# A change to a kernel

A Trainium2 kernel in raw Bass. Each change is traced through the code before it is run; then its result is given, and at the end why.

## The inputs

From the reference program:

~~~python
D_MODEL = 1024
BATCH = 1
SEQ = 256
DEPTH = 2
D_FF = 2816
GDN_HEADS = 8
GDN_DK = 128
GDN_DV = 128
CONV_K = 4
CHUNK = 64
MLA_HEADS = 8
Q_LORA = 384
KV_LORA = 256
QK_NOPE = 128
QK_ROPE = 64
V_HEAD = 128
ROPE_THETA = 10000.0
Q_BLOCK = 128
EPS = 1e-6
N_MOD = 9
GDN_QK = GDN_HEADS * GDN_DK
GDN_V = GDN_HEADS * GDN_DV
GDN_CONV_C = 2 * GDN_QK + GDN_V
MLA_QK = QK_NOPE + QK_ROPE
IN_SIZES = (GDN_CONV_C, GDN_V, GDN_HEADS, GDN_HEADS, Q_LORA, KV_LORA, QK_ROPE, D_MODEL, D_MODEL)
N_IN = GDN_CONV_C + GDN_V + 2 * GDN_HEADS + Q_LORA + KV_LORA + QK_ROPE + 2 * D_MODEL
GRID_W = 64
CTX_LEN = 256
N_MIXERS = 3
SSD_D_INNER = 2 * D_MODEL
SSD_HEAD_DIM = 64
SSD_N_HEADS = SSD_D_INNER // SSD_HEAD_DIM
SSD_N_GROUPS = 4
SSD_D_STATE = 128
SSD_CONV_W = 5
SSD_CHUNK = 128
SSD_GN = SSD_N_GROUPS * SSD_D_STATE
SSD_CONV_DIM = SSD_D_INNER + 2 * SSD_GN
SSD_IN_DIM = SSD_D_INNER + SSD_CONV_DIM + 2 * SSD_N_HEADS
POOL_WINDOWS = (2, 4, 8, 16)
POOL_GROUPS = 4
HY_ORDER = 2
def setup_inputs(seed=0):
    out = dict(first_inputs(seed))
    for name, value in second_inputs(seed + 1).items():
        if name != "x":
            out[name + "_2"] = value
    return out
def setup_inputs(seed=0):
    import zlib
    import numpy as np
    out = dict(_drawn_inputs(seed))
    spreads = {}
    factors = {'ada_b': 2.724,
     'mla_q_lat_gain': 8.0,
     'mla_kv_lat_gain': 4.514,
     'mla_q_norm': 8.0,
     'mla_k_norm': 8.0,
     'ctx_2': 3.927,
     'c_ctx_2': 3.368,
     'ssd_conv_b_2': 8.0,
     'ssd_d_2': 6.351,
     'ssd_norm_g_2': 13.66,
     'pool_b_2': 33.154,
     'pool_scale_2': 7.406}
    for name, (base, spread) in spreads.items():
        noise = np.random.default_rng([zlib.crc32(name.encode()), seed]).standard_normal(out[name].shape)
        drawn = base * np.exp(spread * noise) if base else spread * noise
        out[name] = __import__('jax').numpy.asarray(drawn.astype(out[name].dtype))
    for name, factor in factors.items():
        out[name] = (out[name] * factor).astype(out[name].dtype)
    return out
~~~

## The kernel

This version passes the check below. Parts that the changes do not touch are left out, as marked.

~~~python
import math
from contextlib import ExitStack
import numpy as np
import concourse.bass as bass
from concourse import mybir
from concourse.alu_op_type import AluOpType as ALU
ACT = mybir.ActivationFunctionType
F32, F32R, I32 = mybir.dt.float32, mybir.dt.float32r, mybir.dt.int32
AX = mybir.AxisListType
P = 128
T = 256
D = 1024
KD = D // P
FT = 2816 // P
EPS = 1e-6
N_MOD = 9
DEPTH = 2
UNIT = 8
SLOTS = 8
# ... lines 20 to 25 stand in the diff
NEG = -1.0e30
Q_TILES, K_TILES = 8, 8
LAT_Q, LAT_KV = 3, 2
ROPE = 64
ATTN_AHEAD = 3
SCALE = 192.0 ** -0.5
# ... lines 32 to 43 stand in the diff
    ("ada_b", N_MOD * KD), ("gain", 3 * KD), ("conv", 24 * 4), ("out_gain", 1), ("lat_gain", 5),
    ("q_norm", 2), ("k_norm", 2), ("a_log", 1), ("dt_bias", 1),
):
    PAR1[_name] = (_at, _n)
# ... lines 48 to 60 left out
def constants():
    c = np.zeros((P, N_CONST), np.float32)
    i = np.arange(P)
    put = lambda name, a: c.__setitem__((slice(None), slice(CONST[name][0], sum(CONST[name]))), a)
    put("ident", np.eye(P))
    put("ones", 1.0)
    put("neg", np.concatenate([
        np.where(i[None, :] >= i[:, None], 0.0, NEG), np.zeros((P, P)), np.where(i[None, :] <= i[:, None], 0.0, NEG)], 1))
    pair = (i[None, :] // 2 == i[:, None] // 2) & (i[None, :] > i[:, None])
    put("first_t", np.tile(pair, (1, 2)))
    masks = []
    for level in range(LEVELS):
        s = 2 << level
        masks.append((i[:, None] // (2 * s) == i[None, :] // (2 * s)) & (i[:, None] // s > i[None, :] // s))
    put("masks", np.concatenate(masks, 1))
    rot = np.zeros((P, P))
    for b in (0, ROPE):
        for r in range(ROPE // 2):
            rot[b + ROPE // 2 + r, b + r] = -1.0
            rot[b + r, b + ROPE // 2 + r] = 1.0
    put("rot", rot)
    diag = np.where(i[None, :] <= i[:, None], 0.0, NEG)
    put("attn", np.concatenate([diag, np.zeros((P, P)), diag], 1))
    put("inv_freq", (np.float32(10000.0) ** (-np.arange(32, dtype=np.float32) / 32))[i % 32][:, None])
    put("q_scale", np.where(i < HEADS, 1.0 / P, 1.0)[:, None])
    put("eps", EPS)
    c[:, CONST["row"][0] + 15] = 1.0
    for b in range(2):
        half = (i // ROPE == b).astype(np.float32)
        c[:, CONST[f"row_{b}"][0] + 15] = half
# ... lines 91 to 110 left out
def ffn_units(w1, w3, w2):
    up = np.stack([by_tile(w1), by_tile(w3)], 1).reshape(-1, P, UNIT, P)
    down = tiles(w2).transpose(1, 0, 2, 3).reshape(FT, UNIT, P, P).transpose(0, 2, 1, 3)
# ... lines 114 to 118 left out
    for at, v in parts:
        c[at : at + v.shape[0], 0] = v
    return c
def first_mix_units(w_in, q_up, kv_up, branch_a, branch_b, w_out):
    at = np.cumsum([0, 3072, 1024, 8, 8, 384, 256, 64, 1024, 1024])
# ... lines 124 to 138 left out
    out += [gates.reshape(-1, P, UNIT, P), by_tile(w_out)]
# ... lines 140 to 144 left out
def ssd_out_units(w_in, w_out):
    out = tiles(w_out).transpose(1, 0, 2, 3).reshape(KD * 2, UNIT, P, P).transpose(0, 2, 1, 3)
    return [by_tile(w_in[:, :2048]), out]
def pool_units(w):
    w = w.reshape(4, 2, P, 2, P).transpose(0, 3, 1, 2, 4)
    return [w.reshape(2, UNIT, P, P).transpose(0, 2, 1, 3)]
def ada_tiles(w):
    return w.T.reshape(-1, P, D)
class Stage:
    def __init__(self, kind, block, layer, n=0, on_ctx=False, n_conv=0, vec=0, n_vec=3, ada0=0, ada_n=0,
                 gate_add=0.0, gate_scale=None, what=None, ada_units=ADA_UNITS, late_gate=False):
        self.kind, self.block, self.layer = kind, block, layer
# ... lines 157 to 160 left out
        self.n_vec = n_vec
        self.gate_add, self.gate_scale = gate_add, gate_scale
        self.what = what
        self.ada_units = ada_units
# ... lines 165 to 170 stand in the diff
        if self.block == 1:
            at, n = PAR1[name]
            return p.par1[:, self.layer, at : at + n]
        at, n = PAR2[name]
        return p.par2[:, self.layer, at : at + n]
    def at(self, name):
        return self.base.get(name, 0)
UNITS = {"ffn": 2 * FT + FT, "project": 39, "up": 10, "gates": 40, "ssd_out": 32, "pool": 2}
def units_of(st):
    if st.kind == "ssd_in":
        return st.n_conv + 1
    return UNITS.get(st.kind, 0)
def signals(st):
    kind = st.kind
    n = {}
    if kind == "prep":
        n = dict(mod_prep=st.n_vec)
    if kind == "head":
        n = dict(head_row_full=16, head_row_ready=1)
    if kind == "norm":
        n = dict(sq_ready=KD - 1, last_sq=1, sum_done=1, norm_step=1, root_ready=1, rinv_ready=1, scaled=KD, h_rounded=KD, h_ready=KD)
    if kind == "ffn":
        n = dict(gate_act=FT, mid_step=2 * FT, mid_ready=FT, x_ready=KD)
    if kind == "project":
        n = dict(proj_out=39, conv_step=2 * 24, conv_done=24, act_done=24, sq_done=16, sums_done=1,
                 inv_step=2, inv_ready=1, o_root=1, len_row=16, normed=16, conv_pad=4)
    if kind == "gdn":
        n = dict(gdn_step=13, rows_ready=2, cols_ready=2, gate_fn=5, exp_cum=1, cols_done=1, rows_done=8,
                 kb_ready=8, exponent_ready=16, row_exp=8, decay_ready=8, pairs_done=8, pairs_used=16,
                 inv_grown=8 * (LEVELS + 1), turned_done=8, turned_used=8, first_turned=8,
                 first_both=8, lp_done=8 * LEVELS, lq_done=8 * LEVELS, new_ready=8 * LEVELS, wu_done=8,
                 v0_ready=8, state_done=8, state_ready=8, v1_done=8, v1_ready=8, o_done=8,
                 out_ready=8, sums_done=1, o_inv=1, o_sq=8, o_root=1, len_row=8, o_gated=8, oa_ready=8)
    if kind == "up":
# ... lines 205 to 207 left out
    if kind == "attn":
        n = dict(head_rinv=8, head_normed=8, masked=8, scored=8, weighed=8, weights_out=8, weights_turned=8, ob_out=8,
                 mixed=8, max_ready=8, exped=8, den_ready=8)
    if kind == "gates":
        n = dict(gate_act=16, y_step=16, o_split=2, o_rounded=2, y_split=2, y_rounded=2, y_ready=8, x_ready=8)
    if kind == "ssd_in":
# ... lines 214 to 216 left out
    if kind == "state":
        n = dict(sturned=10, sturn_out=10, cols_done=1, cols_ready=1, xw_ready=4, state_sum=8, state_out=8)
    if kind == "mix":
        n = dict(sturned=8, sturn_out=8, cols_done=1, cols_ready=1, cb_done=4, cb_out=4, g_row=64, sx_ready=64,
                 sx_exp=64, g_exp=64, c_dec=64, sw_ready=64, sy_part=64, sy_out=16)
    if kind == "ssd_out":
        n = dict(gate_act=16, sz_gated=16, sz_sq=16, sz_summed=16, sz_var=2, o_root=1, len_row=4, gy_scaled=16,
                 mix_rounded=16, mix_split=16, x_ready=8)
    if kind == "pool":
        n = dict(h_whole=1, sturned=4, sturn_out=4, pooled=8, mix_rounded=8, mix_split=8, pool_out=6,
                 pool_factor=1, pool_step=8, x_ready=8)
    if kind == "final":
        n = dict(sq_ready=KD - 1, last_sq=1, sum_done=1, norm_step=1, root_ready=1, rinv_ready=1, y_normed=8)
    if st.ada_n:
        n |= dict(ada_summed=st.ada_n)
        if kind != "head":
# ... lines 233 to 236 left out
def plan_of(stages):
    base, unit, tile = {}, 0, 0
    for st in stages:
        st.base = dict(base)
        st.unit0 = unit
# ... lines 242 to 246 left out
class Program:
    def __init__(self, nc, ctx, stages, dram):
        self.nc, self.stages, self.dram = nc, stages, dram
        self.n_units, self.n_ada, self.total = plan_of(stages)
        self.ctx = ctx
        sb = lambda name, shape, dt=F32: ctx.enter_context(nc.sbuf_tensor(name, shape, dt))
        self.w_lo = self.over("w_lo", 0, [P, SLOTS, UNIT, P], F32R)
        self.raw = sb("raw", [P, SLOTS, UNIT * P])
        self.w_hi = sb("w_hi", [P, SLOTS, UNIT, P], F32R)
# ... lines 256 to 260 left out
        self.tmp = sb("tmp", [P, KD, T])
        self.c_row = self.tmp[:, 0:4].rearrange("p m n -> p (m n)")
# ... lines 263 to 266 left out
        self.const = sb("const", [P, N_CONST])
        self.par1 = sb("par1", [P, DEPTH, N_PAR1])
        self.par2 = sb("par2", [P, DEPTH, N_PAR2])
# ... lines 270 to 280 left out
        self.exp_cols = sb("exp_cols", [P, HEADS])
        self.beta_exp = sb("beta_exp", [P, HEADS])
        self.mx, self.nmx, self.den, self.rden = (sb(n, [P, 2, 2]) for n in ("mx", "nmx", "den", "rden"))
        self.u_hi = self.over("u_hi", 0, [P, FT, T], F32R)
# ... lines 285 to 290 stand in the diff
        self.conv_in = self.over("conv_in", 39936, [P, 4, 264])
        self.inv = self.over("inv", 44160, [P, 16, T])
        self.kb = self.over("kb", 44160, [P, GROUP, T])
        self.decay = self.over("decay", 48256, [P, GROUP, T])
# ... lines 295 to 334 left out
        self.h_f32 = self.tmp
# ... lines 336 to 339 left out
        self.positions = self.tmp[:, 4].bitcast(I32)
        self.angle = self.tmp[:, 5]
        self.inv_t = self.tmp[:].rearrange("p (i b) n -> p i b n", b=2)
        self.psum = ctx.enter_context(nc.psum_tensor("psum", [P, 8, 512], F32))
        self.sem = {}
        for name in (
            ["loaded", "tables_loaded", "stored", "trig_step", "angles_ready", "trig_done", "rows_cleared", "positions_in", "hi_ready", "lo_ready", "unit_done", "fetched"]
            + [f"raw_full_{s}" for s in range(SLOTS)]
            + [f"ada_full_{s}" for s in range(ADA_SLOTS)]
            + sorted({n for st in stages for n in signals(st)})
        ):
            self.sem[name] = ctx.enter_context(nc.semaphore(name))
    def over(self, name, offset, shape, dt=F32):
        if not offset:
            with self.nc.sbuf_tensor(name, shape, dt) as t:
                return t
        with self.nc.sbuf_tensor(name + "_before", [P, offset // 4], F32):
            with self.nc.sbuf_tensor(name, shape, dt) as t:
                return t
    def c(self, name):
        at, n = CONST[name]
        return self.const[:, at : at + n]
    def pick(self, name, t):
        at = CONST[name][0]
        return self.const[:, at + 15 - t : at + 31 - t]
# ... lines 365 to 370 left out
def groups(eng, n, per, body):
# ... lines 372 to 374 left out
    if whole > 1:
        with eng.Fori(1, whole) as g:
# ... lines 377 to 380 left out
def split_hi(p, act, s, g=0):
    if isinstance(g, int):
        s, g = s + 8 * g, 0
        if s >= p.n_units:
            return
    slot, turn = s % SLOTS, s // SLOTS
    act.wait_ge(p.sem[f"raw_full_{slot}"], g * 16 + (turn + 1) * 16)
    p.nc.scalar.activation(
        p.w_hi[:, slot].rearrange("p k m -> p (k m)"), p.raw[:, slot], ACT.Copy
    ).then_inc(p.sem["hi_ready"], 1)
def split_lo(p, dve, s, g=0):
    if isinstance(g, int):
        s, g = s + 8 * g, 0
        if s >= p.n_units:
            return
    slot = s % SLOTS
    dve.wait_ge(p.sem["hi_ready"], g * 8 + (s + 1))
    p.nc.vector.tensor_tensor(
# ... lines 399 to 412 stand in the diff
            load(g, c)
    for c in range(p.n_units - turns * SLOTS):
        load(turns, c)
def three_pass(p, out, slot, k, hi, lo, start, stop, skip=False):
    mm = p.nc.tensor.matmul
    mm(out, p.w_hi[:, slot, k], hi, start=start, stop=False, skip_group_check=skip)
    mm(out, p.w_lo[:, slot, k], hi, start=False, stop=False, skip_group_check=skip)
    return mm(out, p.w_hi[:, slot, k], lo, start=False, stop=stop, skip_group_check=skip)
def first_pair(p, pe, st, outs):
    a, u0, mm = st.at, st.unit0, p.nc.tensor.matmul
    one_bank = len(outs) == 1
    halves = [outs[0][:, 0:T], outs[0][:, T : 2 * T]] if one_bank else outs
    for b, out in enumerate(halves):
        pe.wait_ge(p.sem["lo_ready"], u0 + b + 1)
        for k in range(UNIT):
# ... lines 428 to 431 left out
            mm(out, p.w_hi[:, slot, k], p.h_hi[:, k], start=start, stop=False, skip_group_check=True)
            mm(out, p.w_lo[:, slot, k], p.h_hi[:, k], start=False, stop=False, skip_group_check=True)
    for b, out in enumerate(halves):
        for k in range(UNIT):
            if b == 0:
                pe.wait_ge(p.sem["h_ready"], a("h_ready") - KD + k + 1)
            ins = mm(out, p.w_hi[:, (u0 + b) % SLOTS, k], p.h_lo[:, k], start=False, stop=k == UNIT - 1,
                     skip_group_check=True)
        ins.then_inc(p.sem["unit_done"], 1)
def ada_load(p, act, s):
    if s >= p.n_ada:
        return
    if s >= ADA_SLOTS:
        act.wait_ge(p.sem["ada_summed"], s - ADA_SLOTS + 1)
    act.dma_start(p.ada_w[:, s % ADA_SLOTS], p.dram["ada"][s]).then_inc(p.sem[f"ada_full_{s % ADA_SLOTS}"], 16)
def ada_dot(p, dve, s, row):
    slot = s % ADA_SLOTS
    dve.wait_ge(p.sem[f"ada_full_{slot}"], 16 * (s // ADA_SLOTS + 1))
    p.nc.vector.tensor_tensor_reduce(
        p.ada_w[:, slot], p.ada_w[:, slot], row, 1.0, 0.0, ALU.mult, ALU.add, p.ada_raw[:, s : s + 1]
    ).then_inc(p.sem["ada_summed"], 1)
# ... lines 453 to 467 stand in the diff
    v, n, prep = p.nc.vector, st.n, st.at("mod_prep")
    k = st.n_vec * KD
    dve.wait_ge(p.sem["ada_summed"], st.ada0 + 3 * n * KD + k)
    raw = p.ada_raw[:, st.ada0 + 3 * n * KD : st.ada0 + 3 * n * KD + k]
    mod = p.mod[:, 3 * n : 3 * n + st.n_vec]
    v.tensor_tensor(
        mod.rearrange("p v m -> p (v m)"), raw, st.par(p, "ada_b")[:, 3 * n * KD : 3 * n * KD + k], ALU.add
    ).then_inc(p.sem["mod_prep"], 1)
    dve.wait_ge(p.sem["mod_prep"], prep + 1)
    v.scalar_tensor_tensor(
        p.mod_a[:, n], mod[:, 1], 1.0, st.par(p, "gain")[:, n * KD : n * KD + KD], ALU.add, ALU.mult
    ).then_inc(p.sem["mod_prep"], 1)
    if st.n_vec == 3:
        v.tensor_scalar(p.mod_g[:, n], mod[:, 2], st.gate_add, st.gate_scale[n], ALU.add, ALU.mult).then_inc(
            p.sem["mod_prep"], 1)
    dve.wait_ge(p.sem["mod_prep"], prep + st.n_vec)
def late_gate(p, dve, st):
    v, n, done = p.nc.vector, st.n, st.at("mod_prep")
    at = (3 * n + 2) * KD
    dve.wait_ge(p.sem["ada_summed"], at + KD)
# ... lines 488 to 490 left out
    dve.wait_ge(p.sem["mod_prep"], done + 1)
    v.tensor_scalar(p.mod_g[:, n], p.mod[:, 3 * n + 2], st.gate_add, st.gate_scale[n], ALU.add, ALU.mult).then_inc(
        p.sem["mod_prep"], 1)
# ... lines 494 to 500 stand in the diff
    if st.on_ctx:
        pool.wait_ge(p.sem["fetched"], 16)
# ... lines 503 to 509 stand in the diff
        dve.wait_ge(p.sem["fetched"], 16)
    if st.unit0:
        dve.wait_ge(p.sem["ada_summed"], a("ada_summed"))
    if a("h_ready"):
# ... lines 514 to 530 stand in the diff
        ins = mm(p.psum[:, 3, c * P : c * P + P], p.root[:, c : c + 1].to_broadcast([P, P]), p.c("ident"),
                 start=True, stop=True)
    ins.then_inc(p.sem["rinv_ready"], 1)
def root_scalar(p, act, st):
    act.wait_ge(p.sem["sum_done"], st.at("sum_done") + 1)
    p.nc.scalar.activation(p.mean[:], p.psum[:, 2, 0:2], ACT.Sqrt, bias=p.c("eps"), scale=1.0 / D).then_inc(
        p.sem["root_ready"], 1)
def root_vector(p, dve, st):
    dve.wait_ge(p.sem["root_ready"], st.at("root_ready") + 1)
# ... lines 540 to 553 stand in the diff
        split_lo(p, dve, nxt.unit0 + AHEAD)
        prep_vector(p, dve, nxt.prep)
# ... lines 556 to 569 stand in the diff
            p.tmp[:, m], x[:, m], p.mod_a[:, st.n, m : m + 1], p.psum[:, 3, 0:T], ALU.mult, ALU.mult
# ... lines 571 to 576 stand in the diff
        p.h_lo[:, m], p.tmp[:, m], p.mod[:, 3 * st.n, m : m + 1], p.h_hi[:, m].bitcast(F32), ALU.add, ALU.subtract
    ).then_inc(p.sem["h_ready"], 1)
def ffn_tensor(p, pe, st):
    a, u0 = st.at, st.unit0
    def up(g, c):
        for b in range(2):
# ... lines 583 to 586 left out
            for k in range(UNIT):
                ins = three_pass(p, p.psum[:, c % 2, b * T : b * T + T], s % SLOTS, k,
                                 p.h_hi[:, k], p.h_lo[:, k], k == 0, k == UNIT - 1)
# ... lines 590 to 598 left out
    for m in range(KD):
        if m >= 4:
            pe.wait_ge(p.sem["x_ready"], a("x_ready") + m - 3)
        for k in range(FT):
            unit, chunk = divmod(m * FT + k, UNIT)
            s = u0 + 2 * FT + unit
            if chunk == 0:
                pe.wait_ge(p.sem["lo_ready"], s + 1)
            if m == 0:
                pe.wait_ge(p.sem["mid_ready"], a("mid_ready") + k + 1)
            ins = three_pass(p, p.psum[:, 4 + m % 4, 0:T], s % SLOTS, chunk, p.u_hi[:, k], p.u_lo[:, k],
# ... lines 610 to 615 stand in the diff
        act.wait_ge(p.sem["h_ready"], a("h_ready"))
        act.dma_start(p.c_row, p.dram["c"][st.vec]).then_inc(p.sem["c_row_full"], 16)
    def loads(first, last):
        for s in range(ada_by(st, first), ada_by(st, last)):
            ada_load(p, act, s + ADA_SLOTS)
    for t in range(FT):
        if t:
            split_hi(p, act, u0 + AHEAD + 2 * t)
            split_hi(p, act, u0 + AHEAD + 2 * t + 1)
# ... lines 625 to 630 left out
        if t:
            loads(2 * t - 2, 2 * t)
    for j in range(FT):
        split_hi(p, act, u0 + AHEAD + 2 * FT + j)
        loads(2 * FT + j - 2 if j == 0 else 2 * FT + j - 1, 2 * FT + j)
    loads(3 * FT - 1, 3 * FT)
def ffn_vector(p, dve, st):
    a, u0, nc, x = st.at, st.unit0, p.nc, st.x(p)
    def dots(first, last):
        if first == 0 and st.ada_n:
            dve.wait_ge(p.sem["c_row_ready"], a("c_row_ready") + 1)
        for s in range(ada_by(st, first), ada_by(st, last)):
            ada_dot(p, dve, s, p.c_row)
    for t in range(FT):
        if t:
            split_lo(p, dve, u0 + AHEAD + 2 * t)
# ... lines 647 to 653 left out
        if t:
            split_lo(p, dve, u0 + AHEAD + 2 * t + 1)
# ... lines 656 to 662 left out
    ends = [(m * FT + FT - 1) // UNIT for m in range(KD)]
    for j in range(FT):
        split_lo(p, dve, u0 + AHEAD + 2 * FT + j)
# ... lines 666 to 697 left out
        ins = nc.tensor.matmul(p.psum[0:16, 6, 0:T], p.pick("row", t), p.inv[:, t], start=t == 0, stop=t == 15)
# ... lines 699 to 714 left out
def project_scalar(p, act, st):
    a, u0, nc = st.at, st.unit0, p.nc
    w = st.par(p, "conv").rearrange("p (t j) -> p t j", j=4)
    if st.layer == 0:
        act.wait_ge(p.sem["h_ready"], a("h_ready"))
        act.dma_start(p.positions, p.dram["positions"]).then_inc(p.sem["positions_in"], 16)
    def head(g, c):
# ... lines 722 to 726 left out
        act.wait_ge(p.sem["loaded"], p.n_loads)
# ... lines 728 to 733 left out
    def silu(g, c):
        act.wait_ge(p.sem["conv_done"], g * 8 + (a("conv_done") + c + 1))
        act.wait_ge(p.sem["loaded"], p.n_loads)
# ... lines 737 to 752 left out
def project_gpsimd(p, pool, st):
# ... lines 754 to 758 left out
    if st.unit0:
        pool.wait_ge(p.sem["unit_done"], st.unit0)
# ... lines 761 to 763 left out
def project_vector(p, dve, st):
# ... lines 765 to 767 left out
    def conv(g, c):
# ... lines 769 to 772 left out
        out, src = p.qkv[:, t], p.conv_in[:, c % 4]
# ... lines 774 to 780 left out
    for t in range(24, 39):
# ... lines 782 to 784 left out
        if t == 32:
# ... lines 786 to 792 left out
            nc.vector.tensor_scalar(rows, rows, p.c("q_scale")[0:16], None, ALU.mult).then_inc(p.sem["inv_ready"], 1)
# ... lines 794 to 801 left out
def gdn_vector(p, dve, st):
# ... lines 803 to 829 left out
    for gq in range(HEADS // GROUP):
        at = lambda name, per: a(name) + gq * per
# ... lines 832 to 853 left out
            link(v.tensor_tensor(p.kb[:, i], p.a_t[:, i], p.c("first_t"), ALU.mult))
# ... lines 855 to 868 left out
        masks = p.c("masks").rearrange("p (l n) -> p l n", n=P)
        with dve.Fori(0, LEVELS) as level:
            for i in range(GROUP):
                dve.wait_ge(p.sem["lp_done"], level * GROUP + (at("lp_done", 4 * LEVELS) + i + 1))
# ... lines 873 to 877 left out
            for i in range(GROUP):
                dve.wait_ge(p.sem["lq_done"], level * GROUP + (at("lq_done", 4 * LEVELS) + i + 1))
# ... lines 880 to 912 left out
        at = lambda name, per: a(name) + gq * per
# ... lines 914 to 938 left out
def gdn_tensor(p, pe, st):
    a, nc, mm = st.at, p.nc, p.nc.tensor.matmul
    ident = p.c("ident")
# ... lines 942 to 951 left out
    for gq in range(HEADS // GROUP):
        at = lambda name, per: a(name) + gq * per
# ... lines 954 to 985 left out
        with pe.Fori(0, LEVELS) as level:
# ... lines 987 to 992 left out
            for i in range(GROUP):
                pe.wait_ge(p.sem["new_ready"], level * GROUP + (at("new_ready", 4 * LEVELS) + i + 1))
# ... lines 995 to 1024 left out
        ins = mm(p.psum[0:16, 0, 0:T], p.pick("row", h), p.inv[:, h], start=h == 0, stop=h == HEADS - 1)
# ... lines 1026 to 1034 left out
def trig_vector(p, dve):
# ... lines 1036 to 1043 left out
    link(v.tensor_scalar(p.angle, p.angle, p.c("inv_freq"), None, ALU.mult))
    for out, shift in ((p.sin, 0.0), (p.cos, 0.25)):
# ... lines 1046 to 1049 left out
        src = p.angle
        for part in TWO_PI:
            link(v.scalar_tensor_tensor(out[:], turns[:], -part, src, ALU.mult, ALU.add))
            src = out[:]
# ... lines 1054 to 1060 left out
def up_gpsimd(p, pool, st):
# ... lines 1062 to 1066 left out
    for j in range(N_UP):
# ... lines 1068 to 1070 left out
        src = p.up_tile(j)
        nc.gpsimd.tensor_tensor(p.tmp[:, j % 8], src, src, ALU.mult).then_inc(p.sem["up_sq"], 1)
def up_tensor(p, pe, st):
    a, u0, nc, mm = st.at, st.unit0, p.nc, p.nc.tensor.matmul
    ones, halves = p.c("ones"), (p.c("half_0"), p.c("half_1"))
# ... lines 1076 to 1091 left out
    def total(j):
        pe.wait_ge(p.sem["up_sq"], a("up_sq") + j + 1)
        sq = p.tmp[:, j % 8]
# ... lines 1095 to 1122 left out
    def turn(j):
# ... lines 1124 to 1126 left out
        src = p.kr[:] if j == 4 else p.qr[:, j]
        mm(p.psum[:, 7, 0:T], p.c("rot"), src, start=True, stop=True).then_inc(p.sem["rope_turned"], 1)
# ... lines 1129 to 1148 left out
        ins = mm(p.psum[:, 6, T + 16 * c : T + 16 * c + 16], p.rinv16[0:16, c * P : c * P + P], p.c("ident")[0:16, 0:16],
                 start=True, stop=True)
# ... lines 1151 to 1176 left out
def up_vector(p, dve, st):
# ... lines 1178 to 1201 left out
    for j in range(5):
        out, src, g = (p.kr[:], p.lat[:, 5], k_norm) if j == 4 else (p.qr[:, j], p.qr[:, j], q_norm)
        v.tensor_scalar(out, src, g[:, 1:2], None, ALU.mult).then_inc(p.sem["rope_in"], 1)
# ... lines 1205 to 1225 left out
    a, nc, mm = st.at, p.nc, p.nc.tensor.matmul
# ... lines 1227 to 1253 left out
                ins = nc.tensor.transpose(p.psum[:, 6 + h % 2, part], p.sm[:, h % (ATTN_AHEAD + 1), part], p.c("ident"))
# ... lines 1255 to 1285 left out
                ins = v.tensor_tensor_reduce(sm[:, part], score[:, part], p.c("attn")[:, part], 1.0, NEG, ALU.add, ALU.max,
                                             p.mx[:, h % 2, c : c + 1])
# ... lines 1288 to 1324 left out
def gates_tensor(p, pe, st):
    a, u0 = st.at, st.unit0
    banks = (0, 1, 2, 3)
    pe.wait_ge(p.sem["ob_out"], a("ob_out"))
    def product(g, c):
        b = c % 4
        src = ((p.h_hi, p.h_lo, 0), (p.o_hi, p.o_lo, 0), (p.h_hi, p.h_lo, 0), (p.o_hi, p.o_lo, 8))[b]
# ... lines 1332 to 1339 left out
        for k in range(UNIT):
            ins = three_pass(p, p.psum[:, banks[b], 0:T], (u0 + c) % SLOTS, k, src[0][:, src[2] + k],
                             src[1][:, src[2] + k], k == 0, k == UNIT - 1)
# ... lines 1343 to 1348 left out
    for m in range(KD):
        s = u0 + 32 + m
        pe.wait_ge(p.sem["lo_ready"], s + 1)
        if m >= 4:
            pe.wait_ge(p.sem["x_ready"], a("x_ready") + m - 3)
        for k in range(UNIT):
# ... lines 1355 to 1361 stand in the diff
    act.wait_ge(p.sem["mixed"], a("mixed"))
    for b, src in enumerate((p.qkv[:, 0:HEADS], p.qn[:])):
        f(p.o_hi[:, 8 * b : 8 * b + 8], src, ACT.Copy).then_inc(p.sem["o_rounded"], 1)
    def gate(g, c):
        split_hi(p, act, u0 + AHEAD + 2 * c, g)
        split_hi(p, act, u0 + AHEAD + 2 * c + 1, g)
# ... lines 1368 to 1377 left out
    for m in range(KD):
        split_hi(p, act, u0 + AHEAD + 32 + m)
def gates_vector(p, dve, st):
    a, u0, v, x = st.at, st.unit0, p.nc.vector, st.x(p)
    for b, src in enumerate((p.qkv[:, 0:HEADS], p.qn[:])):
        dve.wait_ge(p.sem["o_rounded"], a("o_rounded") + b + 1)
        part = slice(8 * b, 8 * b + 8)
        v.tensor_tensor(p.o_lo[:, part], src, p.o_hi[:, part].bitcast(F32), ALU.subtract).then_inc(p.sem["o_split"], 1)
    def branch(g, c):
        split_lo(p, dve, u0 + AHEAD + 2 * c, g)
        split_lo(p, dve, u0 + AHEAD + 2 * c + 1, g)
# ... lines 1389 to 1404 left out
    for m in range(KD):
        split_lo(p, dve, u0 + AHEAD + 32 + m)
# ... lines 1407 to 1415 left out
def ssd_in_tensor(p, pe, st):
    a, u0 = st.at, st.unit0
# ... lines 1418 to 1437 left out
def ssd_in_scalar(p, act, st):
# ... lines 1439 to 1441 left out
    def silu(g, c):
        act.wait_ge(p.sem["conv_done"], g * 4 + (a("conv_done") + c + 1))
        act.wait_ge(p.sem["loaded"], p.n_loads)
# ... lines 1445 to 1474 left out
def ssd_in_gpsimd(p, pool, st):
    pool.wait_ge(p.sem["unit_done"], st.unit0)
# ... lines 1477 to 1479 left out
def ssd_in_vector(p, dve, st):
# ... lines 1481 to 1483 left out
    for t in range(st.n_conv):
# ... lines 1485 to 1487 left out
        out, src = p.sxbc(t), p.sconv_in[:, t % 4]
        for i, j in enumerate((0, 1, 3, 4)):
            if i:
                dve.wait_ge(p.sem["conv_step"], a("conv_step") + 3 * t + i)
            v.scalar_tensor_tensor(out, src[:, j : j + T], w[:, t, j : j + 1], out, ALU.mult, ALU.add).then_inc(
# ... lines 1493 to 1506 left out
    link(v.tensor_tensor_scan(rows, p.c("ones")[0:ROWS, 0:1].to_broadcast([ROWS, T]), decay, 0.0, ALU.mult, ALU.add))
# ... lines 1508 to 1516 left out
def turn_tiles(p, pe, st, sources, sem_done, sem_out):
    a = st.at
    for i, (s0, s1) in enumerate(sources):
        if i >= 4:
            pe.wait_ge(p.sem[sem_out], a(sem_out) + i - 3)
        for n in range(4):
            src = (s0, s1)[n // 2][:, n % 2 * P : n % 2 * P + P]
            ins = p.nc.tensor.transpose(p.psum[:, i % 4, n * P : n * P + P], src, p.c("ident"))
        ins.then_inc(p.sem[sem_done], 1)
def state_tensor(p, pe, st):
    a, mm = st.at, p.nc.tensor.matmul
# ... lines 1528 to 1533 left out
        ins = mm(p.psum[:, 4, c * ROWS : c * ROWS + ROWS], p.rows[0:ROWS, c * P : c * P + P],
                 p.c("ident")[0:ROWS, 0:ROWS], start=True, stop=True)
# ... lines 1536 to 1547 left out
def state_scalar(p, act, st):
    a, f = st.at, p.nc.scalar.activation
    for i in range(10):
        act.wait_ge(p.sem["sturned"], a("sturned") + i + 1)
        to = p.x_tok[:, :, 2 * i * P : 2 * i * P + 2 * P] if i < 8 else p.b_tok[:, :, 2 * (i - 8) * P : 2 * (i - 7) * P]
# ... lines 1553 to 1579 left out
def mix_tensor(p, pe, st):
    a, mm, ident = st.at, p.nc.tensor.matmul, p.c("ident")
# ... lines 1582 to 1649 left out
def mix_vector(p, dve, st):
# ... lines 1651 to 1657 left out
    for i in range(n + 2):
        if i < n:
# ... lines 1660 to 1663 left out
            for j, (s, lo, hi, mask, at) in enumerate(spans(d)):
                ins = v.scalar_tensor_tensor(
                    p.sw[:, i % 4, at : at + hi - lo], p.psum[:, i % 4, lo:hi],
                    p.scols[:, 0, s, d * SH + h : d * SH + h + 1], p.c("neg")[:, mask : mask + hi - lo],
# ... lines 1668 to 1689 left out
def ssd_out_tensor(p, pe, st):
    a, u0, mm = st.at, st.unit0, p.nc.tensor.matmul
    pe.wait_ge(p.sem["sy_out"], a("sy_out"))
    for t in range(N_X):
# ... lines 1694 to 1697 left out
        for k in range(UNIT):
            ins = three_pass(p, p.psum[:, t % 2, 0:T], s % SLOTS, k, p.h_hi[:, k], p.h_lo[:, k], k == 0, k == UNIT - 1)
# ... lines 1700 to 1705 left out
    for g in range(4):
        mm(p.psum[:, g, 0:T], p.c("ident")[0:16, g : g + 1].to_broadcast([16, P]), p.rinv16[0:16],
           start=True, stop=True).then_inc(p.sem["len_row"], 1)
    for m in range(KD):
        if m >= 2:
            pe.wait_ge(p.sem["x_ready"], a("x_ready") + m - 1)
        for b in range(2):
            s = u0 + N_X + 2 * m + b
            pe.wait_ge(p.sem["lo_ready"], s + 1)
            for k in range(UNIT):
                if m == 0:
                    pe.wait_ge(p.sem["mix_split"], a("mix_split") + 8 * b + k + 1)
# ... lines 1718 to 1723 stand in the diff
                       skip_group_check=True).then_inc(p.sem["sz_summed"], 1)
def ssd_out_scalar(p, act, st):
    a, u0, f = st.at, st.unit0, p.nc.scalar.activation
    for t in range(N_X):
        split_hi(p, act, u0 + AHEAD + t)
# ... lines 1729 to 1734 left out
    for t in range(N_X):
        act.wait_ge(p.sem["gy_scaled"], a("gy_scaled") + t + 1)
        f(p.gy_hi[:, t], p.sxbc(t), ACT.Copy).then_inc(p.sem["mix_rounded"], 1)
        if t < 2:
            split_hi(p, act, u0 + AHEAD + N_X + t)
    for t in range(2, N_X):
        split_hi(p, act, u0 + AHEAD + N_X + t)
def ssd_out_gpsimd(p, pool, st):
    a = st.at
    for t in range(N_X):
# ... lines 1745 to 1747 left out
        p.nc.gpsimd.tensor_tensor(p.tmp[:, t % 8], p.sxbc(t), p.sxbc(t), ALU.mult).then_inc(p.sem["sz_sq"], 1)
def ssd_out_vector(p, dve, st):
    a, u0, v, x = st.at, st.unit0, p.nc.vector, st.x(p)
    for t in range(N_X):
        split_lo(p, dve, u0 + AHEAD + t)
# ... lines 1753 to 1762 left out
    for t in range(N_X):
# ... lines 1764 to 1769 left out
        if t % 8 == 7:
            split_lo(p, dve, u0 + AHEAD + N_X + t // 8)
    low(N_X - 1)
    for t in range(2, N_X):
        split_lo(p, dve, u0 + AHEAD + N_X + t)
# ... lines 1775 to 1778 left out
def out_x(p, dve, st, x, m):
    dve.wait_ge(p.sem["unit_done"], st.unit0 + N_X + 2 * m + 2)
# ... lines 1781 to 1784 left out
    a, u0, mm = st.at, st.unit0, p.nc.tensor.matmul
# ... lines 1786 to 1851 left out
def fetch_scalar(p, act, st):
    if st.at("x_ready"):
        act.wait_ge(p.sem["x_ready"], st.at("x_ready"))
    if st.what == "ctx":
        act.dma_start(p.ctx_x[:], p.dram["ctx"]).then_inc(p.sem["fetched"], 16)
    else:
        act.dma_start(p.means[:], p.dram["means"]).then_inc(p.sem["fetched"], 16)
STAGES = {
    "tensor": dict(norm=norm_tensor, ffn=ffn_tensor, project=project_tensor, gdn=gdn_tensor,
                   up=up_tensor, attn=attn_tensor, gates=gates_tensor, ssd_in=ssd_in_tensor, state=state_tensor,
                   mix=mix_tensor, ssd_out=ssd_out_tensor, pool=pool_tensor, final=norm_tensor),
    "scalar": dict(norm=norm_scalar, ffn=ffn_scalar, project=project_scalar, gdn=gdn_scalar, up=up_scalar,
                   attn=attn_scalar, gates=gates_scalar, ssd_in=ssd_in_scalar, state=state_scalar, mix=mix_scalar,
                   ssd_out=ssd_out_scalar, pool=pool_scalar, final=root_scalar, fetch=fetch_scalar),
    "vector": dict(norm=norm_vector, ffn=ffn_vector, project=project_vector, gdn=gdn_vector,
                   up=up_vector, attn=attn_vector, gates=gates_vector, ssd_in=ssd_in_vector, state=state_vector,
                   mix=mix_vector, ssd_out=ssd_out_vector, pool=pool_vector, final=final_vector),
    "gpsimd": dict(norm=norm_gpsimd, final=norm_gpsimd,
                   project=project_gpsimd, up=up_gpsimd, ssd_in=ssd_in_gpsimd, mix=mix_gpsimd, ssd_out=ssd_out_gpsimd),
}
ADA_FIRST = (0, 72, 144, 184, 256)
ADA_HEAD = 16
def plan():
    stages = []
    tile = 0
    def add(kind, **more):
        stages.append(Stage(kind, **more))
    def branch(n, vec, tiles, which, n_vec=3, fetch=None, **more):
        nonlocal tile
        late = not which and not n
        add("prep", n=n, n_vec=2 if late else n_vec, ada0=ADA_FIRST[which], **more)
        add("norm", n=n, **more)
        stages[-1].prep = stages[-2]
        if fetch:
            add("fetch", what=fetch, **more)
        if n != 1:
            add("ffn", n=n, vec=vec, ada0=tile, ada_n=tiles, late_gate=late, ada_units=64 if late else ADA_UNITS, **more)
            tile += tiles
    more = dict(block=1, layer=0, gate_add=1.0, gate_scale=(0.5, 0.5, 0.5))
    add("head", ada_n=ADA_HEAD, **more)
    tile += ADA_HEAD
    for layer in range(DEPTH):
        more["layer"] = layer
        branch(0, 0, (72 - ADA_HEAD, 28)[layer], layer, **more)
        branch(1, 0, 0, layer, **more)
        for kind in ("project", "gdn", "up", "attn", "gates"):
            add(kind, n=1, **more)
# ... lines 1899 to 1913 left out
    add("pool", n=1, **more)
    branch(2, 1, 0, 4, **more)
    add("final", **more)
# ... lines 1917 to 1942 stand in the diff
                sp.wait_ge(p.sem["y_normed"], p.total["y_normed"])
            sp.dma_start(out, (p.tmp if "y_normed" in p.total else p.x)[:]).then_inc(p.sem["stored"], 16)
            sp.wait_ge(p.sem["stored"], 16)
        @block.gpsimd
        def _(pool):
            nc.gpsimd.memset(p.rows[:], 0.0).then_inc(p.sem["rows_cleared"], 1)
            pool.wait_ge(p.sem["loaded"], n_loads)
            walk(pool, "gpsimd")
        @block.scalar
# ... lines 1952 to 1971 stand in the diff
            pe.wait_ge(p.sem["tables_loaded"], 16)
            pe.wait_ge(p.sem["loaded"], n_loads)
            walk(pe, "tensor")
def gather_inputs(i):
# ... lines 1976 to 1984 left out
    ffn = lambda l, n: ffn_units(g("ffn_w_gate")[l, n], g("ffn_w_up")[l, n], g("ffn_w_down")[l, n])
    w_in = g("ssd_w_in")[0]
    units += ffn(0, 0) + ssd_in_units(w_in, True) + ffn(0, 0) + ssd_in_units(w_in, False)
    units += ssd_out_units(w_in, g("ssd_w_out")[0]) + ffn(0, 1) + ffn(1, 0) + pool_units(g("pool_w")[0]) + ffn(1, 1)
    stream = np.concatenate(units, 0)
    stream = stream.reshape(-1, P, UNIT * P)
    ada = np.concatenate([ada_tiles(f("ada_w")[l]) for l in layers] + [
        ada_tiles(g("ada_w")[0][:, : 5 * D]), ada_tiles(g("ada_w")[0]), ada_tiles(g("ada_w")[1])], 0)
    par1 = np.stack([np.concatenate([
# ... lines 1994 to 2000 left out
    par2 = np.stack([np.concatenate([
# ... lines 2002 to 2007 left out
    c = np.stack([np.broadcast_to(row, (P, D)) for row in (f("c")[0], g("c")[0], g("c_ctx"))])
    tokens = lambda x: x.T.reshape(KD, P, T).transpose(1, 0, 2)
    return dict(stream=stream, ada=ada, par1=par1, par2=par2, c=c, x=tokens(f("x")[0]), ctx=tokens(g("ctx")[0]), means=window_means(), const=constants(),
                positions=np.broadcast_to(f("positions").astype(np.int32), (P, T)))
def kernel(**inputs):
# ... lines 2013 to 2016 left out
    dram = {
        k: nc.dram_tensor(k + "_dram", v.shape, mybir.dt.from_np(v.dtype), kind="ExternalInput").ap()
        for k, v in arrays.items()
    }
    out = nc.dram_tensor("out_dram", (P, KD, T), F32, kind="ExternalOutput").ap()
    build(nc, dram, out, plan())
# ... lines 2023 to 2025 left out
~~~

## The check

Each version is built for the chip and then run in the instruction-level simulator with its race detector on. The run must end, and the outputs must be finite and agree with the reference within bounds. A version can fail by a data race, a semaphore race, a deadlock, NaN or inf, wrong values, a read of memory that it has not written, or a refusal by the build. The simulator fills memory that was never written with NaN and refuses most reads of bytes that still belong to an earlier tile.

## Change 1, to the kernel above

~~~diff
--- before.py
+++ after.py
@@ -20,6 +20,7 @@
 AHEAD = 4
 ADA_SLOTS = 4
 ADA_UNITS = 60
+HEAD_SPLITS = (9, 11, 13)
 HEADS = 8
 GROUP = 4
 LEVELS = 6
@@ -32,12 +33,13 @@
 CONST = {}
 _at = 0
 for _name, _n in (
-    ("ident", P), ("ones", P), ("neg", 3 * P), ("first_t", 2 * P), ("masks", LEVELS * P), ("rot", P),
-    ("attn", 3 * P), ("inv_freq", 1), ("row", 31), ("row_0", 31), ("row_1", 31), ("half_0", 1), ("half_1", 1), ("q_scale", 1), ("eps", 1),
+    ("ident", P), ("ones", P), ("eps", 1), ("neg", 3 * P), ("first_t", 2 * P), ("masks", LEVELS * P), ("rot", P),
+    ("attn", 3 * P), ("inv_freq", 1), ("row", 31), ("row_0", 31), ("row_1", 31), ("half_0", 1), ("half_1", 1), ("q_scale", 1),
 ):
     CONST[_name] = (_at, _n)
     _at += _n
 N_CONST = _at
+N_FIRST = sum(CONST["eps"])
 PAR1 = {}
 _at = 0
 for _name, _n in (
@@ -165,6 +167,10 @@
         self.late_gate = late_gate
         self.norm = None
         self.led = False
+        self.summed = 0
+        self.by_ffn = False
+    def sq(self, p):
+        return p.ffn_sq if self.by_ffn else p.tmp
     def x(self, p):
         return p.ctx_x if self.on_ctx else p.x
     def par(self, p, name):
@@ -285,6 +291,7 @@
         self.u_lo = self.over("u_lo", 22528, [P, FT, T], F32R)
         self.mid = self.over("mid", 45056, [P, 2, T])
         self.gate = self.over("gate", 47104, [P, 2, T])
+        self.ffn_sq = self.over("ffn_sq", 66560, [P, KD, T])
         self.qkv = self.over("qkv", 0, [P, 24, T])
         self.z = self.over("z", 24576, [P, HEADS, T])
         self.lat = self.over("lat", 32768, [P, 7, T])
@@ -399,14 +406,18 @@
         p.w_lo[:, slot].rearrange("p k m -> p (k m)"), p.raw[:, slot],
         p.w_hi[:, slot].rearrange("p k m -> p (k m)").bitcast(F32), ALU.subtract,
     ).then_inc(p.sem["lo_ready"], 1)
-def load_units(p, sp):
+def load_units(p, sp, late):
     w = p.dram["stream"]
     def load(g, c):
         if not isinstance(g, int) or g > 0:
             sp.wait_ge(p.sem["unit_done"], g * SLOTS + (c - SLOTS + 1))
         sp.dma_start(p.raw[:, c], w[g * SLOTS + c]).then_inc(p.sem[f"raw_full_{c}"], 16)
     for c in range(SLOTS):
+        if c == len(HEAD_SPLITS):
+            sp.wait_ge(p.sem["ada_summed"], ADA_HEAD - 3)
         load(0, c)
+    for to, src in late:
+        sp.dma_start(to, src).then_inc(p.sem["tables_loaded"], 16)
     turns = p.n_units // SLOTS
     with sp.Fori(1, turns) as g:
         for c in range(SLOTS):
@@ -453,15 +464,27 @@
 def c_row_silu(p, act, st):
     act.wait_ge(p.sem["c_row_full"], st.at("c_row_full") + 16)
     p.nc.scalar.activation(p.c_row, p.c_row, ACT.Silu).then_inc(p.sem["c_row_ready"], 1)
-def head_scalar(p, act, st):
+def head_scalar(p, act, st, first):
     act.wait_ge(p.sem["head_row_full"], 16)
     p.nc.scalar.activation(p.head_row[:], p.head_row[:], ACT.Silu).then_inc(p.sem["head_row_ready"], 1)
     for s in range(st.ada_n):
         ada_load(p, act, s + ADA_SLOTS)
-def head_vector(p, dve, st):
+        if s == 10:
+            act.wait_ge(p.sem["tables_loaded"], 16)
+            root_scalar(p, act, first)
+        if s in HEAD_SPLITS:
+            split_hi(p, act, HEAD_SPLITS.index(s))
+def head_vector(p, dve, st, first):
     dve.wait_ge(p.sem["head_row_ready"], 1)
     for s in range(st.ada_n):
         ada_dot(p, dve, s, p.head_row[:])
+        if s == 5:
+            dve.wait_ge(p.sem["loaded"], p.n_loads)
+            last_square(p, dve, first)
+        if s == 12:
+            root_vector(p, dve, first)
+        if s in HEAD_SPLITS:
+            split_lo(p, dve, HEAD_SPLITS.index(s))
 def ada_by(st, unit):
     return st.ada0 + min(unit, st.ada_units) * st.ada_n // st.ada_units
 def prep_vector(p, dve, st):
@@ -494,7 +517,7 @@
     dve.wait_ge(p.sem["mod_prep"], done + 2)
 def norm_gpsimd(p, pool, st):
     a, x = st.at, st.x(p)
-    if st.unit0:
+    if st.unit0 and not st.by_ffn:
         pool.wait_ge(p.sem["ada_summed"], a("ada_summed"))
     if a("h_ready"):
         pool.wait_ge(p.sem["h_ready"], a("h_ready"))
@@ -503,7 +526,7 @@
     for m in range(KD - 1):
         if a("x_ready"):
             pool.wait_ge(p.sem["x_ready"], a("x_ready") - KD + m + 1)
-        p.nc.gpsimd.tensor_tensor(p.tmp[:, m], x[:, m], x[:, m], ALU.mult).then_inc(p.sem["sq_ready"], 1)
+        p.nc.gpsimd.tensor_tensor(st.sq(p)[:, m], x[:, m], x[:, m], ALU.mult).then_inc(p.sem["sq_ready"], 1)
 def last_square(p, dve, st):
     a, x, m = st.at, st.x(p), KD - 1
     if st.on_ctx:
@@ -514,17 +537,22 @@
         dve.wait_ge(p.sem["h_ready"], a("h_ready"))
     if a("x_ready"):
         dve.wait_ge(p.sem["x_ready"], a("x_ready"))
-    p.nc.vector.tensor_tensor(p.tmp[:, m], x[:, m], x[:, m], ALU.mult).then_inc(p.sem["last_sq"], 1)
+    p.nc.vector.tensor_tensor(st.sq(p)[:, m], x[:, m], x[:, m], ALU.mult).then_inc(p.sem["last_sq"], 1)
+def norm_sum(p, pe, st, m):
+    mm, ones = p.nc.tensor.matmul, p.c("ones")[:, 0:1]
+    if m < KD - 1:
+        pe.wait_ge(p.sem["sq_ready"], st.at("sq_ready") + m + 1)
+    else:
+        pe.wait_ge(p.sem["last_sq"], st.at("last_sq") + 1)
+    for c in range(2):
+        ins = mm(p.psum[:, 2, c : c + 1], st.sq(p)[:, m, c * P : c * P + P], ones, start=m == 0 and c == 0,
+                 stop=m == KD - 1, skip_group_check=True)
+    st.summed = m + 1
+    return ins
 def norm_tensor(p, pe, st):
-    a, mm, ones = st.at, p.nc.tensor.matmul, p.c("ones")[:, 0:1]
-    for m in range(KD):
-        if m < KD - 1:
-            pe.wait_ge(p.sem["sq_ready"], a("sq_ready") + m + 1)
-        else:
-            pe.wait_ge(p.sem["last_sq"], a("last_sq") + 1)
-        for c in range(2):
-            ins = mm(p.psum[:, 2, c : c + 1], p.tmp[:, m, c * P : c * P + P], ones, start=m == 0 and c == 0,
-                     stop=m == KD - 1, skip_group_check=True)
+    a, mm = st.at, p.nc.tensor.matmul
+    for m in range(st.summed, KD):
+        ins = norm_sum(p, pe, st, m)
     ins.then_inc(p.sem["sum_done"], 1)
     pe.wait_ge(p.sem["norm_step"], a("norm_step") + 1)
     for c in range(2):
@@ -540,14 +568,18 @@
     p.nc.vector.reciprocal(p.root[:], p.mean[:]).then_inc(p.sem["norm_step"], 1)
 def norm_scalar(p, act, st):
     a = st.at
-    for s in range(2):
-        split_hi(p, act, st.unit0 + AHEAD + s)
-    root_scalar(p, act, st)
+    if st.unit0:
+        for s in range(2):
+            split_hi(p, act, st.unit0 + AHEAD + s)
+        root_scalar(p, act, st)
     for m in range(KD):
         act.wait_ge(p.sem["scaled"], a("scaled") + m + 1)
         p.nc.scalar.activation(
             p.h_hi[:, m], p.tmp[:, m], ACT.Identity, bias=p.mod[:, 3 * st.n, m : m + 1]
         ).then_inc(p.sem["h_rounded"], 1)
+    if not st.unit0:
+        for s in range(len(HEAD_SPLITS), AHEAD + 2):
+            split_hi(p, act, s)
 def lead(p, dve, st):
     nxt = st.norm
     if nxt.kind == "norm":
@@ -556,14 +588,15 @@
     nxt.led = True
 def norm_vector(p, dve, st):
     nc, a, x = p.nc, st.at, st.x(p)
-    if not st.led:
-        last_square(p, dve, st)
-        split_lo(p, dve, st.unit0 + AHEAD)
+    if not st.unit0:
         prep_vector(p, dve, st.prep)
     else:
         last_square(p, dve, st)
-    root_vector(p, dve, st)
-    split_lo(p, dve, st.unit0 + AHEAD + 1)
+        if not st.led:
+            split_lo(p, dve, st.unit0 + AHEAD)
+            prep_vector(p, dve, st.prep)
+        root_vector(p, dve, st)
+        split_lo(p, dve, st.unit0 + AHEAD + 1)
     dve.wait_ge(p.sem["rinv_ready"], a("rinv_ready") + 1)
     for m in range(KD):
         nc.vector.scalar_tensor_tensor(
@@ -571,6 +604,9 @@
         ).then_inc(p.sem["scaled"], 1)
     for m in range(KD):
         norm_lo(p, dve, st, m)
+    if not st.unit0:
+        for s in range(len(HEAD_SPLITS), AHEAD + 2):
+            split_lo(p, dve, s)
 def norm_lo(p, dve, st, m):
     dve.wait_ge(p.sem["h_rounded"], st.at("h_rounded") + m + 1)
     p.nc.vector.scalar_tensor_tensor(
@@ -610,6 +646,10 @@
                              k == 0, k == FT - 1)
             if chunk == UNIT - 1:
                 ins.then_inc(p.sem["unit_done"], 1)
+            if m == KD - 1 and k == 17:
+                norm_sum(p, pe, st.norm, m - 1)
+        if 1 <= m < KD - 1:
+            norm_sum(p, pe, st.norm, m - 1)
 def ffn_scalar(p, act, st):
     a, u0, nc = st.at, st.unit0, p.nc
     if st.ada_n:
@@ -1355,7 +1395,11 @@
             if m == 0 and k % 4 == 0:
                 pe.wait_ge(p.sem["y_split"], a("y_split") + k // 4 + 1)
             ins = three_pass(p, p.psum[:, 4 + m % 4, 0:T], s % SLOTS, k, p.h_hi[:, k], p.h_lo[:, k], k == 0, k == UNIT - 1)
+            if m == KD - 1 and k == UNIT - 3:
+                norm_sum(p, pe, st.norm, m - 1)
         ins.then_inc(p.sem["unit_done"], 1)
+        if 1 <= m < KD - 1:
+            norm_sum(p, pe, st.norm, m - 1)
 def gates_scalar(p, act, st):
     a, u0, f = st.at, st.unit0, p.nc.scalar.activation
     act.wait_ge(p.sem["ob_out"], a("ob_out"))
@@ -1718,6 +1762,10 @@
                 ins = three_pass(p, p.psum[:, 4 + m % 2, 0:T], s % SLOTS, k, p.gy_hi[:, 8 * b + k], p.gy_lo[:, 8 * b + k],
                                  k == 0 and b == 0, k == UNIT - 1 and b == 1)
             ins.then_inc(p.sem["unit_done"], 1)
+            if m == KD - 1 and b == 0:
+                norm_sum(p, pe, st.norm, m - 1)
+        if 1 <= m < KD - 1:
+            norm_sum(p, pe, st.norm, m - 1)
 def sz_sum(p, pe, st, t):
     pe.wait_ge(p.sem["sz_sq"], st.at("sz_sq") + t + 1)
     p.nc.tensor.matmul(p.psum[0:16, 6, 0:T], p.pick("row", t // 4), p.tmp[:, t % 8], start=t == 0, stop=t == N_X - 1,
@@ -1917,26 +1965,29 @@
     for at, st in enumerate(stages):
         if st.kind in ("ffn", "gates", "ssd_out"):
             st.norm = next(nxt for nxt in stages[at + 1 :] if nxt.kind != "prep")
+            st.norm.by_ffn = st.kind == "ffn"
     return stages
 def build(nc, dram, out, stages):
     with ExitStack() as ctx:
         p = Program(nc, ctx, stages, dram)
-        tables = [(p.const[:], dram["const"])]
-        loads = [(p.par1[:], dram["par1"]), (p.par2[:], dram["par2"]), (p.x[:], dram["x"])]
+        loads = [(p.par1[:], dram["par1"]), (p.x[:], dram["x"])]
+        late = [(p.const[:, N_FIRST:], dram["const"][:, N_FIRST:]), (p.par2[:], dram["par2"])]
         n_loads = p.n_loads = 16 * len(loads)
         block = ctx.enter_context(nc.Block())
+        first = next(st for st in stages if st.kind == "norm")
         def walk(eng, which):
             for st in stages:
+                if st.kind == "project":
+                    eng.wait_ge(p.sem["tables_loaded"], 48)
                 if st.kind in STAGES[which]:
                     STAGES[which][st.kind](p, eng, st)
         @block.sync
         def _(sp):
             sp.dma_start(p.head_row[:], dram["c"][0]).then_inc(p.sem["head_row_full"], 16)
-            for to, src in tables:
-                sp.dma_start(to, src).then_inc(p.sem["tables_loaded"], 16)
+            sp.dma_start(p.const[:, :N_FIRST], dram["const"][:, :N_FIRST]).then_inc(p.sem["tables_loaded"], 16)
             for to, src in loads:
                 sp.dma_start(to, src).then_inc(p.sem["loaded"], 16)
-            load_units(p, sp)
+            load_units(p, sp, late)
             if "x_ready" in p.total:
                 sp.wait_ge(p.sem["x_ready"], p.total["x_ready"])
             if "y_normed" in p.total:
@@ -1952,20 +2003,14 @@
         def _(act):
             for s in range(ADA_SLOTS):
                 ada_load(p, act, s)
-            head_scalar(p, act, stages[0])
+            head_scalar(p, act, stages[0], first)
             act.wait_ge(p.sem["rows_cleared"], 1)
-            act.wait_ge(p.sem["tables_loaded"], 16)
-            for s in range(AHEAD):
-                split_hi(p, act, s)
             walk(act, "scalar")
         @block.vector
         def _(dve):
-            head_vector(p, dve, stages[0])
+            head_vector(p, dve, stages[0], first)
             dve.wait_ge(p.sem["tables_loaded"], 16)
-            dve.wait_ge(p.sem["loaded"], n_loads)
             dve.wait_ge(p.sem["rows_cleared"], 1)
-            for s in range(AHEAD):
-                split_lo(p, dve, s)
             walk(dve, "vector")
         @block.tensor
         def _(pe):
~~~

### Trace

1. Hunks in order.
- `HEAD_SPLITS = (9, 11, 13)` is added.
- `eps` moves to const column 256, and `N_FIRST` = 257.
- `Stage` gains `summed`, `by_ffn` and `sq`.
- `ffn_sq` is an overlay at bytes 66560 to 74752.
- `load_units` waits `ada_summed` >= 13 before slot 3, then issues two late DMAs on `tables_loaded`.
- The head functions interleave the first norm's root, last square and three splits.
- `norm_gpsimd` and `last_square` write `st.sq(p)`.
- `norm_sum` is split out and called inside ffn, gates and ssd_out on bank 2.
- `norm_scalar` and `norm_vector` get a first-norm form.
- `build` shortens the loads, adds a wait for 48 at `project`, and drops the initial splits.

2. Constants. ident fills 0:128, ones 128:256, eps 256:257. `put` goes by name, so the order may change. The first norm reads ones, ident and eps, all inside `[:, :N_FIRST]`. The rest and `par2` arrive late. Printed ffn and norm code uses no other table, and `walk` waits `tables_loaded` 48 at the first `project`. 48 is all three DMAs, so that wait is exact. The late write at column 257 onward shares no bytes with the columns being read.

3. Head, scalar against vector. Could they deadlock?
- s=0..8: act loads tile s+4 after `ada_summed` >= s+1, and dve runs dot s.
- s=5: dve waits `loaded` 32 and writes `tmp[:, 7]`.
- s=9: act loads 13 after count 10, which dot 9 gives, then split_hi(0). dve's split_lo(0) waits `hi_ready` 1.
- s=10: act loads 14, waits tables 16, then `sum_done` 1. PE needs `sq_ready` 7 from Pool and `last_sq` 1 from dve s=5. Both come.
- s=11: tile 15 and split 1.
- s=12: dot 12 uses tile 12, loaded at act s=8, then `root_vector` waits `root_ready`, given at act s=10.
- s=13: act needs count 14, from the dot after that root, then split 2.

Every wait has an earlier supplier. Sync's wait for 13 is met by dot 12, and slots 0 to 2 are loaded before it, which serve splits 0 to 2.

4. Split counts. Units 0,1,2 are split in the head, then `range(3, 6)` in norm on both engines, then ffn starts at u0+4+2=6. `hi_ready` and `lo_ready` stay in unit order. `first_pair` waits lo 1 and 2, already given.

5. `tables_loaded` now has three increments of 16. Before the change there was one. Which waits ask for 16? act at s=10, dve after the head, and PE at its start. Can increments other than the first DMA's meet them?

The late DMAs are issued after `sp.wait_ge(p.sem["ada_summed"], ADA_HEAD - 3)`, that is 13, plus loads 3 to 7, which wait for nothing. Does count 13 imply that the first DMA finished? Dot 12 waits `ada_full_0` 64. Tile 12 was loaded by act at s=8, before act's tables wait at s=10. dve's s=5 block waits `loaded` only, a different semaphore. `root_vector`, which does depend on PE and so on the table, comes after dot 12. So nothing before the 13th increment depends on `tables_loaded`.

6. Does the sync queue order them? The Trainium skill's DMA page says completion is not FIFO per issuing engine, and that two DMAs in flight sharing one semaphore can fill each other's count. The late const DMA's engine increments may therefore complete the 16 while part of the first DMA has not landed. `load_units` never waits for `tables_loaded`. The PE wait likewise has no order with the late issue. Both "different increments can meet it" and "an increment not ordered with the wait" hold, and PE would then read ident and ones unordered with their writer. In time the first DMA is very early and will almost surely be done, so values would be right. The ordering is still not established. A count of 14 would have followed `root_vector`; 13 does not.

7. `loaded` has two DMAs and every wait takes 32, the total. It closes. `raw_full` and `ada_full` are per slot.

8. `norm_sum` in ffn. After column m (1..6) it sums m-1, so 0..5. At m=7, k=17 it sums 6, and `norm_tensor` finishes with 7. Could PE starve dve? Column 0 ends in chunk 21, unit 2, which completes at m=1, k=1. Column 6 ends in chunk 153, unit 19, which completes at m=7, k=5. Each needed `unit_done` precedes the sum. Pool no longer waits for `ada_summed` when `by_ffn`, so the dots do not hold it. In gates and ssd_out a column ends with its own unit, and sum m-1 follows column m (1..6), with sum 6 inside column 7.

`ins` is not overwritten by the ignored return, so `then_inc` still goes on the product's matmul.

9. Bank 2. ffn's printed products use banks 0, 1 and 4 to 7. gates uses 0 to 3, but PE waited for `y_split`, which follows the gate reads, and the sum also follows `x_ready`. ssd_out broadcasts into bank 2, whose readers precede `mix_split`. The start flag is only at m=0, c=0; it clears the bank's bits, c=1 overwrites, and later sums add. No other group opens in bank 2 meanwhile.

10. `ffn_sq`. Its writers are Pool for 0..6 and dve for 7, before PE reads. It starts above `gate`'s end of 49152 and `inv`'s end of 60544. The overlays at lines 295 to 334 are left out, so whether an ssd state kept across an ffn lies there cannot be seen. `tmp` is then first written by `scaled`, after `last_square`'s wait for `ada_summed`, so `c_row`'s dots are over.

11. The first norm with `tmp`: Pool waits `loaded`, and the head uses `head_row`, so no clash. A ctx norm after an ffn waits `fetched`; the lines placing that fetch are left out.

12. Weighing. Most new waits and accesses close. The one place that does not is step 5: `tables_loaded` >= 16, now met by any of three DMAs whose completions nothing orders. It is met early, before any later doubt such as hidden overlays. The forecast is a semaphore race; the remaining chance is that the detector treats the early first DMA, or the one queue, as ordered.

Verdict before the run: it fails with a semaphore race (chance of passing: 36 in 100).

### Result

The version passed the check.

## Why change 1 passed

A near version deadlocked:

~~~text
DeadlockException: Deadlock detected!
simulate(): machine quiescent with 52 timeline(s) still parked — deadlock:
  core 0 I-1241: parked on SemWait { wait: SyncWait { sync_type: semaphore, id: 125, ant_name: Some("ada_summed"), wait_mode: sem_ge_imm, wait_value: Some(60), wait_reg: None }, receive_overhead_ns: 4 }
  core 0 I-14340: parked on SemWait { wait: SyncWait { sync_type: semaphore, id: 216, ant_name: Some("sq_ready"), wait_mode: sem_ge_imm, wait_value: Some(8), wait_reg: None }, receive_overhead_ns: 29 }
~~~

From that version to this one:

~~~diff
--- before.py
+++ after.py
@@ -169,4 +169,7 @@
         self.led = False
         self.summed = 0
+        self.by_ffn = False
+    def sq(self, p):
+        return p.ffn_sq if self.by_ffn else p.tmp
     def x(self, p):
         return p.ctx_x if self.on_ctx else p.x
@@ -289,4 +292,5 @@
         self.mid = self.over("mid", 45056, [P, 2, T])
         self.gate = self.over("gate", 47104, [P, 2, T])
+        self.ffn_sq = self.over("ffn_sq", 66560, [P, KD, T])
         self.qkv = self.over("qkv", 0, [P, 24, T])
         self.z = self.over("z", 24576, [P, HEADS, T])
@@ -514,5 +518,5 @@
 def norm_gpsimd(p, pool, st):
     a, x = st.at, st.x(p)
-    if st.unit0:
+    if st.unit0 and not st.by_ffn:
         pool.wait_ge(p.sem["ada_summed"], a("ada_summed"))
     if a("h_ready"):
@@ -523,5 +527,5 @@
         if a("x_ready"):
             pool.wait_ge(p.sem["x_ready"], a("x_ready") - KD + m + 1)
-        p.nc.gpsimd.tensor_tensor(p.tmp[:, m], x[:, m], x[:, m], ALU.mult).then_inc(p.sem["sq_ready"], 1)
+        p.nc.gpsimd.tensor_tensor(st.sq(p)[:, m], x[:, m], x[:, m], ALU.mult).then_inc(p.sem["sq_ready"], 1)
 def last_square(p, dve, st):
     a, x, m = st.at, st.x(p), KD - 1
@@ -534,5 +538,5 @@
     if a("x_ready"):
         dve.wait_ge(p.sem["x_ready"], a("x_ready"))
-    p.nc.vector.tensor_tensor(p.tmp[:, m], x[:, m], x[:, m], ALU.mult).then_inc(p.sem["last_sq"], 1)
+    p.nc.vector.tensor_tensor(st.sq(p)[:, m], x[:, m], x[:, m], ALU.mult).then_inc(p.sem["last_sq"], 1)
 def norm_sum(p, pe, st, m):
     mm, ones = p.nc.tensor.matmul, p.c("ones")[:, 0:1]
@@ -542,5 +546,5 @@
         pe.wait_ge(p.sem["last_sq"], st.at("last_sq") + 1)
     for c in range(2):
-        ins = mm(p.psum[:, 2, c : c + 1], p.tmp[:, m, c * P : c * P + P], ones, start=m == 0 and c == 0,
+        ins = mm(p.psum[:, 2, c : c + 1], st.sq(p)[:, m, c * P : c * P + P], ones, start=m == 0 and c == 0,
                  stop=m == KD - 1, skip_group_check=True)
     st.summed = m + 1
@@ -1962,4 +1966,5 @@
         if st.kind in ("ffn", "gates", "ssd_out"):
             st.norm = next(nxt for nxt in stages[at + 1 :] if nxt.kind != "prep")
+            st.norm.by_ffn = st.kind == "ffn"
     return stages
 def build(nc, dram, out, stages):
~~~

The riskiest place is `norm_sum` inside `ffn_tensor`. PE now waits in the middle of the ffn for Pool's squares, so Pool must not wait for anything that needs the rest of the ffn.

In the near version Pool wrote `p.tmp`, whose first four tiles are `c_row`. It therefore waited for every dot: `ada_summed` 16 + 56 = 72 for the second norm. The first ffn spreads those dots over 64 of its 66 units.

After column 1, PE asks for `sq_ready` 7 + 1 = 8, which is I-14340. By then 44 of 176 down chunks are issued, so 44 + 5 = 49 units are complete. The remaining splits and dots need further `unit_done`. The other parked wait, `ada_summed` 60, is likely act's `ada_load` of tile 63 (63 - 4 + 1). It shows the count had not reached 60, so Pool could not pass 72. The message does not print Pool's wait.

Here `if st.unit0 and not st.by_ffn:` drops Pool's wait. `p.ffn_sq if self.by_ffn else p.tmp` makes that safe, since the squares no longer overwrite `c_row`. `last_square` keeps its `ada_summed` wait, but PE needs that square only in `norm_tensor`, after the ffn.

The deciding rule comes from the code: a mid-stage wait must be suppliable by work already released.

On a chip. No chip run of this version is shown, and a pass in the simulator leaves that open.

The trace in hindsight. Steps 5 and 6 led to the wrong forecast. `ADA_HEAD - 3` is 13, and dot 12 does precede `root_vector`, but step 5's "nothing before the 13th increment depends on `tables_loaded`" is false. Before dot 12, dve runs `split_lo` at s=11, which waits `hi_ready` 2. Act gives that in `split_hi` at s=11, after its s=10 block has waited `tables_loaded` 16 and `sum_done` 1. The Trainium skill's DMA page does warn about DMAs in flight sharing one semaphore, but here the late DMAs are issued only after the first table DMA's full 16 has arrived. Step 6 is therefore false too where it says the ordering is not established and that PE's wait has no order with the late issue: `sum_done` 1 comes from PE after its own wait for 16. Step 12 built the forecast on this missed chain.

Step 8 visited the place that mattered but closed it in one sentence, "so the dots do not hold it". It did not count 72 against the units PE had released, nor say that `c_row` in `p.tmp[:, 0:4]` is why the buffer had to move. `self.c_row = self.tmp[:, 0:4]` and the ffn's `ada_by` pacing show both. Its chunk numbers (21, 153, and k = 1 and 5) recount correctly.

To carry over. When a consumer's wait is moved into the middle of a stage, follow its producer's waits and count whether they can be met by work issued before that point; if one guarded a shared buffer, check that the new buffer removes the need for it.
